# A change to a kernel

A Trainium2 kernel in raw Bass for eight cores. Each change is traced through the code before it is run; then its result is given, and at the end why.

## The inputs

From the reference program:

~~~python
D_MODEL = 2048
BATCH = 4
SEQ = 4096
DEPTH = 1
N_BRANCH = 2
BRANCH_WIDTH = 2048
GMLP_WIDTH = BRANCH_WIDTH
GMLP_GROUPS = 8
GMLP_GROUP_DIM = GMLP_WIDTH // GMLP_GROUPS
GMLP_CHUNK = 128
SSD_WIDTH = BRANCH_WIDTH
SSD_HEAD_DIM = 64
SSD_HEADS = SSD_WIDTH // SSD_HEAD_DIM
SSD_GROUPS = 8
SSD_HEADS_PER_GROUP = SSD_HEADS // SSD_GROUPS
SSD_STATE = 128
SSD_CONV = 4
SSD_CHUNK = 128
SSD_CONV_DIM = SSD_WIDTH + 2 * SSD_GROUPS * SSD_STATE
SSD_NORM_GROUP = SSD_WIDTH // SSD_GROUPS
IN_PROJ_DIM = 3 * GMLP_WIDTH + SSD_WIDTH + SSD_CONV_DIM + SSD_HEADS + N_BRANCH * D_MODEL
EPS = 1e-5
kernel_name = "hybrid_gmlp_ssd_gated_merge"
def setup_inputs(seed: int = 0) -> dict:
    key = jax.random.key(seed)
    ks = jax.random.split(key, 17)
    nrm = jax.random.normal
    x = nrm(ks[0], (BATCH, SEQ, D_MODEL), jnp.float32)
    norm_w = 1.0 + 0.02 * nrm(ks[1], (DEPTH, D_MODEL), jnp.float32)
    w_in = nrm(ks[2], (DEPTH, D_MODEL, IN_PROJ_DIM), jnp.float32) * D_MODEL ** -0.5
    b_gate = 0.02 * nrm(ks[3], (DEPTH, N_BRANCH, D_MODEL), jnp.float32)
    ln_v_w = 1.0 + 0.02 * nrm(ks[4], (DEPTH, GMLP_WIDTH), jnp.float32)
    ln_v_b = 0.02 * nrm(ks[5], (DEPTH, GMLP_WIDTH), jnp.float32)
    w_spatial = nrm(ks[6], (DEPTH, GMLP_GROUPS, GMLP_CHUNK, GMLP_CHUNK), jnp.float32) * GMLP_CHUNK ** -0.5
    b_spatial = 1.0 + 0.1 * nrm(ks[7], (DEPTH, GMLP_GROUPS, GMLP_CHUNK), jnp.float32)
    conv_w = jax.random.uniform(ks[8], (DEPTH, SSD_CONV, SSD_CONV_DIM), jnp.float32, -1.0, 1.0) * SSD_CONV ** -0.5
    conv_b = 0.02 * nrm(ks[9], (DEPTH, SSD_CONV_DIM), jnp.float32)
    dt0 = jnp.exp(jax.random.uniform(ks[10], (DEPTH, SSD_HEADS), jnp.float32, np.log(1e-3), np.log(1e-1)))
    dt_bias = dt0 + jnp.log(-jnp.expm1(-dt0))
    a_log = jnp.log(jax.random.uniform(ks[11], (DEPTH, SSD_HEADS), jnp.float32, 1.0, 16.0))
    d_skip = 1.0 + 0.1 * nrm(ks[12], (DEPTH, SSD_HEADS), jnp.float32)
    ssm_norm_w = 1.0 + 0.02 * nrm(ks[13], (DEPTH, SSD_WIDTH), jnp.float32)
    w_branch = nrm(ks[14], (DEPTH, N_BRANCH, BRANCH_WIDTH, D_MODEL), jnp.float32) * BRANCH_WIDTH ** -0.5
    w_out = nrm(ks[15], (DEPTH, D_MODEL, D_MODEL), jnp.float32) * D_MODEL ** -0.5
    final_norm_w = 1.0 + 0.02 * nrm(ks[16], (D_MODEL,), jnp.float32)
    return {"x": x, "norm_w": norm_w, "w_in": w_in, "b_gate": b_gate, "ln_v_w": ln_v_w, "ln_v_b": ln_v_b,
            "w_spatial": w_spatial, "b_spatial": b_spatial, "conv_w": conv_w, "conv_b": conv_b,
            "dt_bias": dt_bias, "a_log": a_log, "d_skip": d_skip, "ssm_norm_w": ssm_norm_w,
            "w_branch": w_branch, "w_out": w_out, "final_norm_w": final_norm_w}
~~~

## The kernel

This version passes the check below. Parts that the changes do not touch are left out, as marked.

~~~python
import numpy as np
from contextlib import ExitStack
import concourse.bass as bass
import concourse.mybir as mybir
from concourse.bass_utils import run_bass_kernel_spmd
F32 = mybir.dt.float32
BF16 = mybir.dt.bfloat16
AF = mybir.ActivationFunctionType
ALU = mybir.AluOpType
D = 2048
E = 2048
O1, O2, O3, O4 = 2048, 4096, 6144, 8192
OB = O4 + 2048
OC = OB + 1024
O5 = O4 + 4096
O6 = O5 + 32
EPS = 1e-5
NSLOT = 8
NXT = 3
NRS = 8
NCV = 3
NCA = 4
C_NW, C_LNW, C_LNB, C_CW, C_CB, C_SNW, C_BG, C_FW, C_DS, C_FLAG = 0, 16, 32, 48, 176, 208, 224, 256, 272, 288
NCOL = 289
NBLK = 176
# ... lines 26 to 43 left out
def is_main(p):
    return p >= 4
def pass_start(p):
    return 24.0 * p if p < 4 else 97.0 + 176.0 * (p - 4)
class Plan:
    def __init__(self):
        self.items = []
    def put(self, beat, *unit):
        self.items.append((beat, len(self.items), unit))
    def order(self):
        return [u for _, _, u in sorted(self.items)]
def conv_block(pl, t, p, n, i, silu):
    pl.put(t, "pj", p, n, i)
    pl.put(t + 1.05, "ev", p, n, i)
    pl.put(t + 1.3, "tp", p, n, i)
    pl.put(silu, "si", p, n, i)
# ... lines 60 to 80 left out
def plan_norm(pl, p, t_sq, step_sq, t_sc, step_sc):
    for k in range(16):
        pl.put(t_sq + k * step_sq, "sq", p, k)
        if p > 4:
            pl.put(t_sq + 0.6 + k * step_sq, "na", "x", p, k)
        if p <= 4 or k == 15:
            pl.put(t_sq + 1.2 + k * step_sq, "nx", p, k)
        pl.put(t_sc + k * step_sc, "sc", p, k)
    pl.put(t_sq + 1.3 + 15 * step_sq, "rs", p)
def plan_main(pl, p):
# ... lines 91 to 99 left out
    for cb in range(16):
# ... lines 101 to 108 left out
    for g in range(8):
# ... lines 110 to 126 left out
        pl.put(t + 7.4, "hb", p, g, 0)
        pl.put(t + 8.8, "hb", p, g, 1)
        pl.put(t + 9.0, "hb", p, g, 2)
        pl.put(t + 10.4, "hb", p, g, 3)
        pl.put(t + 7.9, "cb", p, g)
        pl.put(t + 8.2, "cm", p, g)
        for hl in range(4):
            pl.put(t + 9.2 + 0.5 * hl, "sg", p, g, hl)
            pl.put(t + 9.5 + 0.5 * hl, "re", p, g, hl)
        for j in range(2):
            pl.put(t + 11.2 + 0.01 * j, "eb", p, g, j)
        pl.put(t + 12.0, "ex", p, g)
        pl.put(t + 13.2, "yf", p, g)
        pl.put(t + 13.4, "yt", p, g)
        pl.put(t + 13.5, "sm", p, g)
        pl.put(t + 16.2, "yd", p, g)
        pl.put(t + 16.4, "yu", p, g)
        pl.put(t + 18.3, "ys", p, g)
# ... lines 145 to 167 left out
        pl.put(b - 2.7, "db", p)
        pl.put(b - 2.6, "dw", p)
        pl.put(b - 1.3, "dx", p)
        pl.put(b - 1.2, "de", p)
        pl.put(b + 0.9, "ac", p)
        pl.put(b + 1.0, "at", p)
    else:
        pl.put(b + 0.6, "da", p)
        pl.put(b + 0.8, "dt", p)
        pl.put(b + 2.6, "db", p)
        pl.put(b + 2.8, "dw", p)
        pl.put(b + 4.2, "dx", p)
        pl.put(b + 5.9, "de", p)
        pl.put(b + 0.2, "fh")
        pl.put(b + 5.0, "fH")
        pl.put(b + 4.6, "ac", p)
        pl.put(b + 4.7, "at", p)
def make_schedule():
    pl = Plan()
    plan_norm(pl, 0, -20.0, 0.5, -9.0, 0.5)
    pl.put(0.1, "su")
    pl.put(8.6, "k0", 0)
    pl.put(8.7, "k0", 1)
    pl.put(10.0, "kc")
    for p in range(4):
        plan_prefix(pl, p)
    for p in range(4, 8):
        plan_main(pl, p)
    for beat, _, u in sorted(pl.items):
        if u[0] == "sc" and u[1] < 4:
            pl.put(beat + 0.3, "xl", u[1] + 1, u[2])
        if u[0] == "sq" and u[1] > 4:
            pl.put(pass_start(u[1] - 1) + 98.2 + 2 * u[2], "xs", u[1], u[2])
        if u[0] == "ev" and u[2] == "o":
            b, d = pass_start(u[1]), u[3]
            pl.put(b + 130.0 + 4 * d if d < NRS else b + 161.5 + d - NRS, "xr", u[1], d)
    return pl.order(), {u: beat for beat, _, u in pl.items}
SCHED, BEAT = make_schedule()
CONVS = [u[1:] for u in SCHED if u[0] == "ev" and u[2] in ("x", "B", "C")]
CONV_AT = {v: i for i, v in enumerate(CONVS)}
WEIGHTS = []
# ... lines 209 to 213 left out
W_AT = {w: i for i, w in enumerate(WEIGHTS)}
def weight_given_back(w):
    p, name, i = w
    if name == "v":
        return ("vv", p, i // 4, 3)
    return ("pj", p, name, i)
def bank_given_back(u):
# ... lines 221 to 230 left out
    if k == "tr":
        return ("xd" if is_main(a[0]) else "xe",) + a
    if k == "st":
        return ("Hn", a[0], a[1], 2 * a[2] + 1 if is_main(a[0]) else 0)
    if k in ("nx", "nf", "da"):
        return ({"nx": "rq", "nf": "fq", "da": "d5"}[k], a[0])
    return ({"ch": "hoc", "vv": "bn", "mx": "mk", "k0": "rsw", "ac": "at1", "cb": "cm", "sg": "re", "eb": "E2",
             "yf": "yt", "yd": "yu", "yn": "ye"}[k],) + a
def released_by(u):
    k, a = u[0], u[1:]
    if k == "eb":
        return ("ex",) + a[:2]
    if k == "st":
        return ("hc", a[0], a[1], 2 * a[2] + 1 if is_main(a[0]) else 0)
    return ({"pj": "ev", "vv": "v1", "mx": "mk", "cb": "cm", "sg": "re", "yn": "ye", "ac": "at", "tr": "tv", "ch": "cx"}.get(k, k),) + a
LATE = {"tr": 0.9, "st": 0.7, "sg": 0.3, "vv": 0.4, "mx": 0.4}
def given_back_beat(u):
    return BEAT[released_by(u)] + LATE.get(u[0], 0.0)
def bank_plan():
    held, at, free = {}, {}, {}
    for u in SCHED:
        k = u[0]
        if k in ("pj", "ch", "vv", "mx", "k0", "ac", "cb", "sg", "eb", "yn", "tr", "st"):
            banks = [min((0, 1, 2, 3, 4, 7), key=lambda b: given_back_beat(held[b]) if b in held else -100.0)]
        elif k in ("yf", "yd"):
            banks = [5, 6]
        elif k == "nf" or k == "nx" and u[2] == (0 if u[1] <= 4 else 15):
            banks = [5]
        elif k == "da":
            banks = [6]
        else:
            continue
        at[u], free[u] = banks[0], []
        for b in banks:
            if b in held and bank_given_back(held[b]) not in free[u]:
                free[u].append(bank_given_back(held[b]))
            held[b] = u
    return at, free
BANK, BANK_FREE = bank_plan()
class Signals:
    def __init__(self, nc, es, known):
        self.nc, self.es, self.known = nc, es, known
        self.sems, self.value, self.count = {}, {}, {}
    def sem(self, kind):
        if kind not in self.sems:
            self.sems[kind] = self.es.enter_context(self.nc.semaphore("s_" + kind))
        return self.sems[kind]
    def on(self, kind, *key, by=1):
        n = self.value.get(kind, 0) + by
        self.value[kind] = n
        self.count[(kind,) + key] = n
        return self.sem(kind), by
    def at(self, kind, *key):
        return self.sem(kind), (self.known[(kind,) + key] if self.known else 1)
def build_program():
    known = {}
    for _ in range(2):
        nc, known = _build(known)
    return nc
def _build(known):
    nc = bass.Bass("TRN2", target_bir_lowering=False)
    x_all = nc.dram_tensor("x_all", [8, 128, 8192], F32, kind="ExternalInput").ap()
    wn = nc.dram_tensor("wn", [NBLK, 128, 2048], F32, kind="ExternalInput").ap()
    wdt_d = nc.dram_tensor("wdt", [128, 512], F32, kind="ExternalInput").ap()
    cols_d = nc.dram_tensor("cols", [128, NCOL], F32, kind="ExternalInput").ap()
    rows_d = nc.dram_tensor("rows", [128, 64], F32, kind="ExternalInput").ap()
    bsb_d = nc.dram_tensor("bsb", [128, 1024], F32, kind="ExternalInput").ap()
    wst_d = nc.dram_tensor("wst", [128, 1024], F32, kind="ExternalInput").ap()
    out_d = nc.dram_tensor("out", [4, 128, 8192], F32, kind="ExternalOutput").ap()
    with ExitStack() as es:
        sg = Signals(nc, es, known)
        on, at = sg.on, sg.at
        def sb(name, shape, dt):
            return es.enter_context(nc.sbuf_tensor("sb_" + name, shape, dt))
# ... lines 305 to 308 left out
        mg = vm[:].rearrange("p (k t) -> p k t", k=16)
# ... lines 310 to 313 left out
        cols = sb("cols", [128, NCOL], F32)
        rows = sb("rows", [128, 64], F32)
        ident = sb("ident", [128, 128], BF16)
        tri = sb("tri", [128, 128], BF16)
        ones = sb("ones", [128, 128], BF16)
        mask = sb("mask", [128, 128], F32)
        pick = sb("pick", [128, 32], BF16)
        pick64 = sb("pick64", [128, 32, 64], BF16)
        WgT = sb("WgT", [128, 8, 128], BF16)
        Kc = sb("Kc", [128, 16, 128], F32)
        hlast = sb("hlast", [128, 16, 4], BF16)
        wdt = sb("wdt", [128, 16, 32], BF16)
        negA = sb("negA", [128, 32], F32)
        H = sb("H", [128, 8, 256], F32)
# ... lines 328 to 340 left out
        scT = sb("scT", [128, 4, 512], BF16)
        dec = sb("dec", [128, 4, 512], F32)
        gat = dec[:].rearrange("p (a h) t -> p a h t", h=2)
        e2 = sb("e2", [128, 2, 512], F32)
        yac = sb("yac", [128, 2, 512], F32)
        yrs = sb("yrs", [128, 512], F32)
        acT = sb("acT", [128, 512], BF16)
        cbs = sb("cbs", [128, 512], F32)
        gz = sb("gz", [128, 2, 512], F32)
        gmx = sb("gmx", [128, 512], F32)
        acr = gmx
        xrs = sb("xrs", [128, 512], F32)
        dtt = sb("dtt", [128, 4, 32], F32)
        adt = sb("adt", [128, 4, 32], F32)
        adt_hi = sb("adt_hi", [128, 4, 4, 32], BF16)
        adt_lo = sb("adt_lo", [128, 4, 4, 32], BF16)
        acum = sb("acum", [128, 4, 32], F32)
        aend = sb("aend", [128, 4, 32], F32)
        w2 = sb("w2", [128, 4, 32], F32)
        edec = sb("edec", [128, 4, 32], F32)
        dtmp = sb("dtmp", [128, 4, 32], F32)
        vst = sb("vst", [128, 4, 4, 6], F32)
        mv = sb("mv", [128, 4, 2], F32)
        vrs = sb("vrs", [128, 2, 4], F32)
        ps = es.enter_context(nc.psum_tensor("ps", [128, 4096], F32))
        fout = [e2[:, 0, :], e2[:, 1, :], yac[:, 0, :], yac[:, 1, :]]
        frs = yrs
        def fo_place(p, d):
            return homes[d] if p == 7 else fout[d % 4]
        def fo_by_pool(p, d):
            return p == 7 and d % 3 == 2
# ... lines 372 to 382 left out
        def pb(b, lo=0, hi=512):
            return ps[:, b * 512 + lo:b * 512 + hi]
        def trbank(b):
            return pb(b).bitcast(BF16)[:, 0:768].rearrange("p (c n) -> p c n", c=2)
        y2 = ps[:, 5 * 512:7 * 512]
        def hT(p):
            return hT1 if p in (1, 3) else hT0
        def bc(ap, n):
            return ap.unsqueeze(len(ap.shape)).broadcast_to(list(ap.shape) + [n])
        dtb_bc = rows[:, 0:32].unsqueeze(1).broadcast_to([128, 4, 32])
        negA_bc = negA[:].unsqueeze(1).broadcast_to([128, 4, 32])
        def wview(w):
            return ring[:, W_AT[w] % NSLOT, :]
        def xtile(u):
            return homes[u[2]] if u[1] > 4 else xnew[:, u[2], :]
        def back2(p, g):
            return (p, g - 2) if g >= 2 else (p - 1, 6 + g)
        def back1(p, g):
            return (p, g - 1) if g else (p - 1, 7)
        def sync(e):
# ... lines 403 to 409 left out
            for u in SCHED:
# ... lines 411 to 415 left out
                elif u[0] == "xs":
# ... lines 417 to 421 left out
                    if k % 2 == 0:
                        e.wait_ge(*at("pj", p - 1, "g0", k // 2))
                    e.dma_start(out=homes[k], in_=x_all[p][:, k * 512:(k + 1) * 512]).then_inc(*on("xl%d" % k, p, by=16))
                elif u[0] == "xr":
                    _, p, d = u
                    if d == 0:
                        e.wait_ge(*at("ga", p, 15))
                    if d < NRS:
                        e.wait_ge(*at("pj", p, "g0", 8 + d))
                    else:
                        e.wait_ge(*at("xn", p, d - NRS))
                    e.dma_start(out=residual[d % NRS], in_=x_all[p][:, d * 512:(d + 1) * 512]).then_inc(
                        *on("xr%d" % (d % NRS), p, d, by=16))
                elif u[0] == "fo":
                    _, p, d = u
                    e.wait_ge(*at("fp" if fo_by_pool(p, d) else "fo", p, d))
                    e.dma_start(out=out_d[p - 4][:, d * 512:(d + 1) * 512], in_=fo_place(p, d)).then_inc(
                        *on("out%d" % (d % 4), p, d, by=16))
            for d in range(12, 16):
                e.wait_ge(*at("out%d" % (d % 4), 7, d))
        def gpsimd(e):
            def load(i):
                p, name, n = WEIGHTS[i]
                if i >= NSLOT:
                    e.wait_ge(*at(*weight_given_back(WEIGHTS[i - NSLOT])))
                e.dma_start(out=ring[:, i % NSLOT, :], in_=wn[block_of(name, n)]).then_inc(
                    *on("w%d" % (i % NSLOT), WEIGHTS[i], by=16))
            e.memset(ones[:], 1.0).then_inc(*on("const", "ones"))
            for i in range(NSLOT):
                if i < 2:
# ... lines 452 to 482 left out
        def tensor(e):
            def bank(u):
                for ev in BANK_FREE[u]:
                    e.wait_ge(*at(*ev))
                return BANK[u]
            def weights_here(w):
                e.wait_ge(*at("w%d" % (W_AT[w] % NSLOT), w))
                return wview(w)
            e.wait_ge(*at("const", "ones"))
            for u in SCHED:
# ... lines 493 to 575 left out
                elif k == "db":
                    _, p = u
                    if p == 0:
                        e.wait_ge(*at("const", "tri"))
                    e.wait_ge(*at("d4", p))
                    for c in range(4):
                        for lhs, o in ((tri, 128), (ones, 256)):
                            e.matmul(pb(6, o + c * 32, o + c * 32 + 32), lhsT=lhs[:], rhs=adt_hi[:, c, 0, :],
                                     start=True, stop=False)
                            m = e.matmul(pb(6, o + c * 32, o + c * 32 + 32), lhsT=lhs[:], rhs=adt_lo[:, c, 0, :],
                                         start=False, stop=True)
                    m.then_inc(*on("db", p))
                elif k == "ac":
                    _, p = u
                    b = bank(u)
                    e.wait_ge(*at("d4", p))
                    for c in range(4):
                        o = pb(b, c * 128, (c + 1) * 128)
                        for src, first in ((adt_hi, True), (adt_lo, False)):
                            m = e.matmul(o, lhsT=src[:, c, :, :].rearrange("p r h -> p (r h)"), rhs=tri[:],
                                         start=first, stop=not first)
                    m.then_inc(*on("ac", p))
                elif k == "tr":
                    _, p, g, q = u
                    par = g % 2
                    trb = trbank(bank(u))
                    if p == 0 and g == 0:
                        e.wait_ge(*at("const", "ident"))
                    e.wait_ge(*at("si", p, "B", g))
                    for c in (2 * q, 2 * q + 1):
# ... lines 606 to 608 left out
                        m = e.transpose(trb[:, c % 2, 256:384], BTg[:, par, cs], ident[:])
                    m.then_inc(*on("tr", p, g, q))
                elif k == "st":
                    _, p, g, q = u
# ... lines 613 to 618 left out
                    else:
                        e.wait_ge(*at("xe", p, g, 1))
                        for c in range(4):
                            m = e.matmul(pb(b, 0, 256), lhsT=btok[:, c, :], rhs=xdec[:, c, :], start=(c == 0), stop=(c == 3))
                    m.then_inc(*on("st", p, g, q))
                elif k == "cb":
                    _, p, g = u
                    par = g % 2
                    b = bank(u)
                    e.wait_ge(*at("si", p, "C", g))
                    for c in range(4):
                        cs = slice(c * 128, (c + 1) * 128)
                        m = e.matmul(pb(b, c * 128, (c + 1) * 128), lhsT=BTg[:, par, cs], rhs=CTg[:, par, cs],
                                     start=True, stop=True)
                    m.then_inc(*on("cb", p, g))
                elif k == "sg":
                    _, p, g, hl = u
                    h = 4 * g + hl
                    b = bank(u)
                    if p == 4 and h == 0:
                        e.wait_ge(*at("c_pick"))
                    if h == 0:
                        e.wait_ge(*at("at3", p))
                    e.matmul(pb(b), lhsT=pick[:, h:h + 1].broadcast_to([128, 128]), rhs=acT[:], start=True, stop=True).then_inc(
                        *on("sg", p, g, hl))
                elif k == "eb":
                    _, p, g, j = u
                    h = 4 * g + 2 * j
                    b = bank(u)
                    e.matmul(pb(b), lhsT=pick64[:, h:h + 2, :].rearrange("p h n -> p (h n)"), rhs=acT[:], start=True, stop=True).then_inc(
                        *on("eb", p, g, j))
                elif k == "yf":
                    _, p, g = u
                    par = g % 2
                    bank(u)
                    e.wait_ge(*at("hb", p, g, 3))
                    for c in range(4):
# ... lines 656 to 660 left out
                elif k == "yd":
                    _, p, g = u
                    bank(u)
                    e.wait_ge(*at("sm", p, g))
                    e.wait_ge(*at("xd", p, g, 1))
                    for c in range(4):
# ... lines 667 to 688 left out
        def scalar(e):
            for u in SCHED:
# ... lines 691 to 815 left out
                elif k == "si":
# ... lines 817 to 823 left out
                    if old[0] >= 0:
                        e.wait_ge(*at("tr", *old, 1))
                    if old[0] >= 4:
                        if n == "C":
# ... lines 828 to 830 left out
                        else:
                            e.wait_ge(*at("yu", *old))
                    e.activation(out=dst, in_=cacc[:, CONV_AT[v] % NCA, :], func=AF.Silu).then_inc(*on("si", *v))
                elif k == "at":
                    _, p = u
                    e.wait_ge(*at("ac", p))
                    if p > 4:
                        e.wait_ge(*at("eb", p - 1, 7, 1))
                    e.copy(out=acT[:], in_=pb(BANK[("ac", p)])).then_inc(*on("at0", p))
                elif k == "hb":
                    _, p, g, c = u
                    if c:
                        e.wait_ge(*at("Hn", p, g, c - 1))
                    else:
                        e.wait_ge(*(at("Hflag") if p == 4 else at("Hn", p - 1, g, 3)))
                        if back2(p, g)[0] >= 4:
                            e.wait_ge(*at("yf", *back2(p, g)))
                        if g == 0 and p > 4:
                            e.wait_ge(*at("nf", p - 1))
                    e.copy(out=Hbf[:, g % 2, c, :], in_=H[:, g, :]).then_inc(*on("hb", p, g, c))
                elif k == "re":
                    _, p, g, hl = u
                    e.wait_ge(*at("sg", p, g, hl))
                    if g:
                        e.wait_ge(*at("sm", p, g - 1))
                    elif p > 4:
                        e.wait_ge(*at("mg", p - 1, 15))
                    if g == 0 and hl == 0:
                        e.wait_ge(*at("d5", p))
                    b = BANK[("sg", p, g, hl)]
                    for c in range(4):
                        m = e.activation(out=dec[:, hl, c * 128:(c + 1) * 128], in_=pb(b, c * 128, (c + 1) * 128), func=AF.Relu,
                                         bias=acum[:, c, 4 * g + hl:4 * g + hl + 1], scale=-1.0)
                    m.then_inc(*on("re", p, g, hl))
                elif k == "ex":
                    _, p, g = u
                    if g:
                        e.wait_ge(*at("yv", p, g - 1))
                    elif p > 4:
                        e.wait_ge(*at("out0", p - 1, 12))
                        e.wait_ge(*at("out1", p - 1, 13))
                    for j in range(2):
                        e.wait_ge(*at("eb", p, g, j))
                        e.activation(out=e2[:, j, :], in_=pb(BANK[("eb", p, g, j)]), func=AF.Exp).then_inc(
                            *on("E2", p, g, j))
                    e.wait_ge(*at("re", p, g, 3))
                    e.activation(out=dec[:], in_=dec[:], func=AF.Exp, scale=-1.0).then_inc(*on("ex", p, g))
                elif k == "ys":
                    _, p, g = u
                    e.wait_ge(*at("yg", p, g))
                    e.wait_ge(*(at("yn", p, g - 1) if g else at("nx", 4, 15) if p == 4 else at("nf", p - 1)))
                    e.activation(out=sqp[:], in_=yac[:], func=AF.Square).then_inc(*on("ys", p, g))
                elif k == "ye":
                    _, p, g = u
                    e.wait_ge(*at("yn", p, g))
                    if g:
                        e.wait_ge(*at("yo", p, g - 1, 1))
# ... lines 888 to 918 left out
        def vector(e):
            for u in SCHED:
                k = u[0]
                if k == "sc":
                    _, p, kc = u
                    e.wait_ge(*at("xl%d" % u[2], u[1]))
                    if kc == 0:
# ... lines 926 to 928 left out
                        elif p > 4:
                            e.wait_ge(*at("pj", p - 1, "g1", 15))
                        elif p >= 2:
                            e.wait_ge(*at("pj", p - 2, "B", 7))
                    e.scalar_tensor_tensor(out=hT(p)[:, kc, :], in0=xtile(u), scalar=cols[:, C_NW + kc:C_NW + kc + 1],
                                           in1=xrs[:], op0=ALU.mult, op1=ALU.mult).then_inc(*on("hT", p, kc))
                elif k == "su":
                    e.wait_ge(*at("kws"))
                    e.tensor_copy(out=WgT[:], in_=ws32).then_inc(*on("wg0"))
                    e.wait_ge(*at("const", "ident"))
                    e.tensor_tensor(out=pick[:], in0=ident[:, 0:32], in1=ident[:, 64:96], op=ALU.add).then_inc(*on("c_pick0"))
                    e.wait_ge(*at("c_pick0"))
                    e.tensor_tensor(out=pick[:], in0=pick[:], in1=ident[:, 96:128], op=ALU.add).then_inc(*on("c_pick1"))
                    e.wait_ge(*at("c_pick1"))
                    e.tensor_copy(out=pick64[:], in_=bc(pick[:], 64)).then_inc(*on("c_pick"))
                elif k == "na":
                    _, what, p, i = u
                    src = sqp[:, i % 2, :] if what == "x" else fsq[i % 4]
                    last = 15 if what == "x" else 13
                    if 0 < i <= last:
                        e.wait_ge(*at("sqp" if what == "x" else "fsq", p, i))
                        if i > 1:
                            e.wait_ge(*at("na", what, p, i - 1))
                        e.tensor_tensor(out=nacc[what], in0=nacc[what], in1=src, op=ALU.add).then_inc(*on("na", what, p, i))
                    if i == last:
                        e.wait_ge(*at("na", what, p, i))
                        e.tensor_copy(out=sqp[:, 0, :], in_=nacc[what]).then_inc(*on("nh0", what, p))
                        e.wait_ge(*at("nh0", what, p))
                        e.tensor_tensor(out=sqp[:, 1, :], in0=nacc[what], in1=sqp[:, 0, :], op=ALU.subtract).then_inc(
                            *on("nh", what, p))
                elif k == "kc":
# ... lines 960 to 965 left out
                elif k == "dt":
# ... lines 967 to 971 left out
                    else:
                        e.wait_ge(*at("krows"))
                    e.tensor_tensor(out=dtmp[:], in0=p6, in1=dtb_bc, op=ALU.add).then_inc(*on("d1", p))
                    e.wait_ge(*at("d3", p))
                    if p == 0:
                        e.tensor_scalar(out=negA[:], in0=negA[:], scalar1=-1.0, scalar2=None, op0=ALU.mult).then_inc(
                            *on("negA"))
                        e.wait_ge(*at("negA"))
                    e.tensor_tensor(out=adt[:], in0=dtt[:], in1=negA_bc, op=ALU.mult).then_inc(*on("d3b", p))
                    e.wait_ge(*at("d3b", p))
                    if p > 4:
                        e.wait_ge(*at("ac", p - 1))
                    elif p:
                        e.wait_ge(*at("db", p - 1))
                    adt4 = adt[:].unsqueeze(2).broadcast_to([128, 4, 4, 32])
                    e.tensor_copy(out=adt_hi[:], in_=adt4).then_inc(*on("d3c", p))
                    e.wait_ge(*at("d3c", p))
                    e.tensor_tensor(out=adt_lo[:], in0=adt4, in1=adt_hi[:], op=ALU.subtract).then_inc(*on("d4", p))
                elif k == "dw":
                    _, p = u
                    e.wait_ge(*at("d5", p))
                    if not is_main(p):
                        for c in (2, 1, 0):
                            if c < 2:
                                e.wait_ge(*at("de%d" % (c + 1), p))
                            e.tensor_tensor(out=aend[:, c, :], in0=aend[:, c, :], in1=aend[:, c + 1, :],
                                            op=ALU.add).then_inc(*on("de%d" % c, p))
                        e.wait_ge(*at("de0", p))
                    e.tensor_tensor(out=dtmp[:], in0=aend[:], in1=acum[:], op=ALU.subtract).then_inc(*on("d6", p))
                elif k == "dx":
                    _, p = u
# ... lines 1003 to 1015 left out
                elif k == "ev":
# ... lines 1017 to 1035 left out
                    elif n == "o":
                        e.wait_ge(*at("pj", p, n, i))
                        e.wait_ge(*at("xr%d" % (i % NRS), p, i))
                        if i == 0:
                            e.wait_ge(*at("pj", p, "b1", 15))
                        e.tensor_tensor(out=xnew[:, i, :], in0=residual[i % NRS], in1=pb(b), op=ALU.add).then_inc(*on("xn", p, i))
                elif k == "tp":
                    v = u[1:]
# ... lines 1044 to 1047 left out
                    for t in (0, 1, 2):
                        if t:
                            e.wait_ge(*at("ct%d" % (t - 1), *v))
                        e.scalar_tensor_tensor(out=cacc[:, m % NCA, :], in0=xpre[:, m % NCV, t:t + 512],
                                               scalar=cols[:, C_CW + 32 * t + ci:C_CW + 32 * t + ci + 1],
                                               in1=cacc[:, m % NCA, :], op0=ALU.mult, op1=ALU.add).then_inc(
                            *on("ct" if t == 2 else "ct%d" % t, *v))
                elif k == "at":
                    _, p = u
                    e.wait_ge(*at("at0", p))
                    if p > 4:
                        e.wait_ge(*at("ga", p - 1, 15))
                    b = BANK[("ac", p)] * 512
                    e.tensor_tensor(out=acr[64:128, :], in0=ps[64:128, b:b + 512], in1=acT[64:128, :],
                                    op=ALU.subtract).then_inc(*on("at1", p))
                    e.wait_ge(*at("at1", p))
                    e.tensor_copy(out=acT[64:128, :], in_=acr[64:128, :]).then_inc(*on("at2", p))
                    e.wait_ge(*at("at2", p))
                    e.tensor_tensor(out=acT[96:128, :], in0=acr[96:128, :], in1=acT[96:128, :], op=ALU.subtract).then_inc(
                        *on("at3", p))
                elif k == "tv":
                    _, p, g, q = u
                    cq = slice(2 * q, 2 * q + 2)
                    hg = slice(4 * g, 4 * g + 4)
                    old = back1(p, g)
                    trb = trbank(BANK[("tr", p, g, q)])
                    xtk = trb[:, :, 0:256].rearrange("p c (h n) -> p c h n", h=4)
                    e.wait_ge(*at("tr", p, g, q))
                    if g == 0:
                        e.wait_ge(*at("d8", p))
                    if old[0] >= 0:
                        e.wait_ge(*at("st", *old, q if is_main(old[0]) else 0))
                    e.tensor_copy(out=btok[:, cq, :], in_=trb[:, :, 256:384]).then_inc(*on("bt", p, g, q))
                    e.tensor_tensor(out=xdec[:, cq, :].rearrange("p c (h n) -> p c h n", h=4), in0=xtk,
# ... lines 1082 to 1112 left out
                    e.tensor_tensor(out=H[:, g, :], in0=H[:, g, :], in1=pb(BANK[("st", p, g, c // 2)], c % 2 * 256, c % 2 * 256 + 256),
                                    op=ALU.add).then_inc(*on("Hn", p, g, c))
                elif k == "cm":
                    _, p, g = u
                    e.wait_ge(*at("cb", p, g))
                    if p == 4 and g == 0:
                        e.wait_ge(*at("const", "mask"))
                    if g:
                        e.wait_ge(*at("sm", p, g - 1))
                    elif p > 4:
                        e.wait_ge(*at("sm", p - 1, 7))
                    e.tensor_tensor(out=cbs[:].rearrange("p (c t) -> p c t", c=4),
                                    in0=pb(BANK[("cb", p, g)]).rearrange("p (c t) -> p c t", c=4),
                                    in1=mask[:].unsqueeze(1).broadcast_to([128, 4, 128]), op=ALU.mult).then_inc(
                        *on("cm", p, g))
                elif k == "yt":
                    _, p, g = u
                    e.wait_ge(*at("yf", p, g))
                    e.wait_ge(*at("E2", p, g, 1))
                    e2f = e2[:].rearrange("p j t -> p (j t)")
                    e.tensor_tensor(out=e2f, in0=e2f, in1=y2, op=ALU.mult).then_inc(*on("yt", p, g))
                elif k == "sm":
                    _, p, g = u
                    e.wait_ge(*at("ex", p, g))
                    e.wait_ge(*at("cm", p, g))
                    if g:
                        e.wait_ge(*at("yd", p, g - 1))
                    elif p > 4:
                        e.wait_ge(*at("yd", p - 1, 7))
                    e.tensor_tensor(out=scT[:], in0=dec[:], in1=cbs[:].unsqueeze(1).broadcast_to([128, 4, 512]),
                                    op=ALU.mult).then_inc(*on("sm", p, g))
                elif k == "yu":
                    _, p, g = u
# ... lines 1146 to 1181 left out
                elif k == "nv":
# ... lines 1183 to 1193 left out
                    e.wait_ge(*at("n4", p))
                    e.wait_ge(*at("v1", p, 3, 3))
                    for c in range(4):
                        e.tensor_scalar(out=vn[:, c, :], in0=vn[:, c, :], scalar1=vrs[:, 0, c:c + 1],
                                        scalar2=vrs[:, 1, c:c + 1], op0=ALU.mult, op1=ALU.add).then_inc(*on("vn", p, c))
                elif k == "mk":
                    _, p, cb = u
                    b = BANK[("mx", p, cb)]
                    e.wait_ge(*at("mx", p, cb))
                    if cb == 0:
                        e.wait_ge(*(at("Kc", 15) if p == 4 else at("fo", p - 1, 15)))
                        e.wait_ge(*at("at3", p))
                    if cb or p > 4:
                        e.wait_ge(*at("ga", *((p, cb - 1) if cb else (p - 1, 15))))
                    else:
                        e.wait_ge(*at("hT", 4, 15))
                    e.scalar_tensor_tensor(out=gmx[:].rearrange("p (c t) -> p c t", c=4),
                                           in0=pb(b).rearrange("p (c t) -> p c t", c=4),
                                           scalar=cols[:, C_LNW + cb:C_LNW + cb + 1],
                                           in1=Kc[:, cb, :].unsqueeze(1).broadcast_to([128, 4, 128]),
                                           op0=ALU.mult, op1=ALU.add).then_inc(*on("mk", p, cb))
                    e.wait_ge(*at("mk", p, cb))
                    e.wait_ge(*at("gm", p, cb))
                    e.tensor_tensor(out=yT[:, cb, :], in0=gz[:, cb % 2, :], in1=gmx[:], op=ALU.mult).then_inc(*on("ga", p, cb))
                elif k == "fo" and not fo_by_pool(*u[1:]):
                    _, p, d = u
# ... lines 1220 to 1233 left out
def _blk(W, c0, n=128):
    w = W[:, c0:c0 + n].reshape(16, 128, n).transpose(1, 0, 2)
    return np.ascontiguousarray(w).reshape(128, 16 * n)
def _col(v):
    v = np.asarray(v, np.float32)
    return v.reshape(-1, 128).T
# ... lines 1240 to 1281 left out
def _xtiles(xb, t0):
    seg = xb[t0:t0 + 2048]
    a = seg.reshape(4, 512, 16, 128).transpose(0, 3, 2, 1)
    return np.ascontiguousarray(a).reshape(4, 128, 8192)
_NC_CACHE = {}
# ... lines 1287 to 1311 left out
~~~

## The check

Each version is built for the chip and then run in the instruction-level simulator with its race detector on. The run must end, and the outputs must be finite and agree with the reference within bounds. A version can fail by a data race, a semaphore race, a deadlock, NaN or inf, wrong values, a read of memory that it has not written, or a refusal by the build. The simulator fills memory that was never written with NaN and refuses most reads of bytes that still belong to an earlier tile. The race detector takes semaphore waits and drains, with what follows from them, as order. Queue order serves between TensorE's matmuls and transposes, except in the row-tile case below; on another engine it does not order a compute instruction's write after an earlier compute instruction's read, whatever the distance. It also counts as data races, when nothing orders them, two engines on one PSUM bank and 32-partition quadrant, reads included; two matmuls from different row tiles of one tiling mode into one bank and quadrant; and two Pool instructions in which different Q7 cores both read or both write the same 16 partitions, the cores being counted from each operand's start partition. A wait on an engine's compute instruction covers its earlier compute instructions. Most reads of SBUF or PSUM bytes last written under another tensor's name are refused, padding included.

## Change 1, to the kernel above

~~~diff
--- before.py
+++ after.py
@@ -130,12 +130,11 @@
         pl.put(t + 10.4, "hb", p, g, 3)
         pl.put(t + 7.9, "cb", p, g)
         pl.put(t + 8.2, "cm", p, g)
+        pl.put(t + 2.8 if g or p > 4 else t + 6.0, "br", p, g)
+        pl.put(t + 7.6, "ee", p, g)
         for hl in range(4):
-            pl.put(t + 9.2 + 0.5 * hl, "sg", p, g, hl)
-            pl.put(t + 9.5 + 0.5 * hl, "re", p, g, hl)
-        for j in range(2):
-            pl.put(t + 11.2 + 0.01 * j, "eb", p, g, j)
-        pl.put(t + 12.0, "ex", p, g)
+            pl.put(t + 8.3 + 0.7 * hl, "re", p, g, hl)
+        pl.put(t + 11.4, "ex", p, g)
         pl.put(t + 13.2, "yf", p, g)
         pl.put(t + 13.4, "yt", p, g)
         pl.put(t + 13.5, "sm", p, g)
@@ -171,6 +170,7 @@
         pl.put(b - 1.2, "de", p)
         pl.put(b + 0.9, "ac", p)
         pl.put(b + 1.0, "at", p)
+        pl.put(b + 1.1, "as", p)
     else:
         pl.put(b + 0.6, "da", p)
         pl.put(b + 0.8, "dt", p)
@@ -182,6 +182,7 @@
         pl.put(b + 5.0, "fH")
         pl.put(b + 4.6, "ac", p)
         pl.put(b + 4.7, "at", p)
+        pl.put(b + 4.8, "as", p)
 def make_schedule():
     pl = Plan()
     plan_norm(pl, 0, -20.0, 0.5, -9.0, 0.5)
@@ -234,23 +235,21 @@
         return ("Hn", a[0], a[1], 2 * a[2] + 1 if is_main(a[0]) else 0)
     if k in ("nx", "nf", "da"):
         return ({"nx": "rq", "nf": "fq", "da": "d5"}[k], a[0])
-    return ({"ch": "hoc", "vv": "bn", "mx": "mk", "k0": "rsw", "ac": "at1", "cb": "cm", "sg": "re", "eb": "E2",
+    return ({"ch": "hoc", "vv": "bn", "mx": "mk", "k0": "rsw", "ac": "at0", "cb": "cm",
              "yf": "yt", "yd": "yu", "yn": "ye"}[k],) + a
 def released_by(u):
     k, a = u[0], u[1:]
-    if k == "eb":
-        return ("ex",) + a[:2]
     if k == "st":
         return ("hc", a[0], a[1], 2 * a[2] + 1 if is_main(a[0]) else 0)
-    return ({"pj": "ev", "vv": "v1", "mx": "mk", "cb": "cm", "sg": "re", "yn": "ye", "ac": "at", "tr": "tv", "ch": "cx"}.get(k, k),) + a
-LATE = {"tr": 0.9, "st": 0.7, "sg": 0.3, "vv": 0.4, "mx": 0.4}
+    return ({"pj": "ev", "vv": "v1", "mx": "mk", "cb": "cm", "yn": "ye", "ac": "at", "tr": "tv", "ch": "cx"}.get(k, k),) + a
+LATE = {"tr": 0.9, "st": 0.7, "vv": 0.4, "mx": 0.4}
 def given_back_beat(u):
     return BEAT[released_by(u)] + LATE.get(u[0], 0.0)
 def bank_plan():
     held, at, free = {}, {}, {}
     for u in SCHED:
         k = u[0]
-        if k in ("pj", "ch", "vv", "mx", "k0", "ac", "cb", "sg", "eb", "yn", "tr", "st"):
+        if k in ("pj", "ch", "vv", "mx", "k0", "ac", "cb", "yn", "tr", "st"):
             banks = [min((0, 1, 2, 3, 4, 7), key=lambda b: given_back_beat(held[b]) if b in held else -100.0)]
         elif k in ("yf", "yd"):
             banks = [5, 6]
@@ -291,6 +290,7 @@
     nc = bass.Bass("TRN2", target_bir_lowering=False)
     x_all = nc.dram_tensor("x_all", [8, 128, 8192], F32, kind="ExternalInput").ap()
     wn = nc.dram_tensor("wn", [NBLK, 128, 2048], F32, kind="ExternalInput").ap()
+    acd = nc.dram_tensor("acd", [4, 32, 512], F32, kind="Internal").ap()
     wdt_d = nc.dram_tensor("wdt", [128, 512], F32, kind="ExternalInput").ap()
     cols_d = nc.dram_tensor("cols", [128, NCOL], F32, kind="ExternalInput").ap()
     rows_d = nc.dram_tensor("rows", [128, 64], F32, kind="ExternalInput").ap()
@@ -317,8 +317,6 @@
         tri = sb("tri", [128, 128], BF16)
         ones = sb("ones", [128, 128], BF16)
         mask = sb("mask", [128, 128], F32)
-        pick = sb("pick", [128, 32], BF16)
-        pick64 = sb("pick64", [128, 32, 64], BF16)
         WgT = sb("WgT", [128, 8, 128], BF16)
         Kc = sb("Kc", [128, 16, 128], F32)
         hlast = sb("hlast", [128, 16, 4], BF16)
@@ -344,16 +342,15 @@
         e2 = sb("e2", [128, 2, 512], F32)
         yac = sb("yac", [128, 2, 512], F32)
         yrs = sb("yrs", [128, 512], F32)
-        acT = sb("acT", [128, 512], BF16)
+        acT = sb("acT", [32, 512], F32)
         cbs = sb("cbs", [128, 512], F32)
         gz = sb("gz", [128, 2, 512], F32)
         gmx = sb("gmx", [128, 512], F32)
-        acr = gmx
         xrs = sb("xrs", [128, 512], F32)
         dtt = sb("dtt", [128, 4, 32], F32)
         adt = sb("adt", [128, 4, 32], F32)
-        adt_hi = sb("adt_hi", [128, 4, 4, 32], BF16)
-        adt_lo = sb("adt_lo", [128, 4, 4, 32], BF16)
+        adt_hi = sb("adt_hi", [128, 4, 32], BF16)
+        adt_lo = sb("adt_lo", [128, 4, 32], BF16)
         acum = sb("acum", [128, 4, 32], F32)
         aend = sb("aend", [128, 4, 32], F32)
         w2 = sb("w2", [128, 4, 32], F32)
@@ -432,6 +429,22 @@
                         e.wait_ge(*at("xn", p, d - NRS))
                     e.dma_start(out=residual[d % NRS], in_=x_all[p][:, d * 512:(d + 1) * 512]).then_inc(
                         *on("xr%d" % (d % NRS), p, d, by=16))
+                elif u[0] == "as":
+                    _, p = u
+                    e.wait_ge(*at("at0", p))
+                    e.dma_start(out=acd[p - 4], in_=acT[:]).then_inc(*on("as", p, by=16))
+                elif u[0] == "br":
+                    _, p, g = u
+                    if g:
+                        e.wait_ge(*at("sm", p, g - 1))
+                    else:
+                        e.wait_ge(*at("as", p))
+                        if p > 4:
+                            e.wait_ge(*at("mg", p - 1, 15))
+                        else:
+                            e.wait_ge(*at("Kc", 15))
+                    e.dma_start(out=dec[:], in_=acd[p - 4][4 * g:4 * g + 4].unsqueeze(0).broadcast_to([128, 4, 512])).then_inc(
+                        *on("br", p, g, by=16))
                 elif u[0] == "fo":
                     _, p, d = u
                     e.wait_ge(*at("fp" if fo_by_pool(p, d) else "fo", p, d))
@@ -580,9 +593,9 @@
                     e.wait_ge(*at("d4", p))
                     for c in range(4):
                         for lhs, o in ((tri, 128), (ones, 256)):
-                            e.matmul(pb(6, o + c * 32, o + c * 32 + 32), lhsT=lhs[:], rhs=adt_hi[:, c, 0, :],
+                            e.matmul(pb(6, o + c * 32, o + c * 32 + 32), lhsT=lhs[:], rhs=adt_hi[:, c, :],
                                      start=True, stop=False)
-                            m = e.matmul(pb(6, o + c * 32, o + c * 32 + 32), lhsT=lhs[:], rhs=adt_lo[:, c, 0, :],
+                            m = e.matmul(pb(6, o + c * 32, o + c * 32 + 32), lhsT=lhs[:], rhs=adt_lo[:, c, :],
                                          start=False, stop=True)
                     m.then_inc(*on("db", p))
                 elif k == "ac":
@@ -590,9 +603,9 @@
                     b = bank(u)
                     e.wait_ge(*at("d4", p))
                     for c in range(4):
-                        o = pb(b, c * 128, (c + 1) * 128)
+                        o = ps[0:32, b * 512 + c * 128:b * 512 + (c + 1) * 128]
                         for src, first in ((adt_hi, True), (adt_lo, False)):
-                            m = e.matmul(o, lhsT=src[:, c, :, :].rearrange("p r h -> p (r h)"), rhs=tri[:],
+                            m = e.matmul(o, lhsT=src[:, c, :], rhs=tri[:],
                                          start=first, stop=not first)
                     m.then_inc(*on("ac", p))
                 elif k == "tr":
@@ -631,22 +644,6 @@
                         m = e.matmul(pb(b, c * 128, (c + 1) * 128), lhsT=BTg[:, par, cs], rhs=CTg[:, par, cs],
                                      start=True, stop=True)
                     m.then_inc(*on("cb", p, g))
-                elif k == "sg":
-                    _, p, g, hl = u
-                    h = 4 * g + hl
-                    b = bank(u)
-                    if p == 4 and h == 0:
-                        e.wait_ge(*at("c_pick"))
-                    if h == 0:
-                        e.wait_ge(*at("at3", p))
-                    e.matmul(pb(b), lhsT=pick[:, h:h + 1].broadcast_to([128, 128]), rhs=acT[:], start=True, stop=True).then_inc(
-                        *on("sg", p, g, hl))
-                elif k == "eb":
-                    _, p, g, j = u
-                    h = 4 * g + 2 * j
-                    b = bank(u)
-                    e.matmul(pb(b), lhsT=pick64[:, h:h + 2, :].rearrange("p h n -> p (h n)"), rhs=acT[:], start=True, stop=True).then_inc(
-                        *on("eb", p, g, j))
                 elif k == "yf":
                     _, p, g = u
                     par = g % 2
@@ -835,8 +832,9 @@
                     _, p = u
                     e.wait_ge(*at("ac", p))
                     if p > 4:
-                        e.wait_ge(*at("eb", p - 1, 7, 1))
-                    e.copy(out=acT[:], in_=pb(BANK[("ac", p)])).then_inc(*on("at0", p))
+                        e.wait_ge(*at("as", p - 1))
+                    b = BANK[("ac", p)] * 512
+                    e.copy(out=acT[:], in_=ps[0:32, b:b + 512]).then_inc(*on("at0", p))
                 elif k == "hb":
                     _, p, g, c = u
                     if c:
@@ -848,31 +846,29 @@
                         if g == 0 and p > 4:
                             e.wait_ge(*at("nf", p - 1))
                     e.copy(out=Hbf[:, g % 2, c, :], in_=H[:, g, :]).then_inc(*on("hb", p, g, c))
-                elif k == "re":
-                    _, p, g, hl = u
-                    e.wait_ge(*at("sg", p, g, hl))
-                    if g:
-                        e.wait_ge(*at("sm", p, g - 1))
-                    elif p > 4:
-                        e.wait_ge(*at("mg", p - 1, 15))
-                    if g == 0 and hl == 0:
-                        e.wait_ge(*at("d5", p))
-                    b = BANK[("sg", p, g, hl)]
-                    for c in range(4):
-                        m = e.activation(out=dec[:, hl, c * 128:(c + 1) * 128], in_=pb(b, c * 128, (c + 1) * 128), func=AF.Relu,
-                                         bias=acum[:, c, 4 * g + hl:4 * g + hl + 1], scale=-1.0)
-                    m.then_inc(*on("re", p, g, hl))
-                elif k == "ex":
+                elif k == "ee":
                     _, p, g = u
                     if g:
                         e.wait_ge(*at("yv", p, g - 1))
                     elif p > 4:
                         e.wait_ge(*at("out0", p - 1, 12))
                         e.wait_ge(*at("out1", p - 1, 13))
+                    e.wait_ge(*at("br", p, g))
                     for j in range(2):
-                        e.wait_ge(*at("eb", p, g, j))
-                        e.activation(out=e2[:, j, :], in_=pb(BANK[("eb", p, g, j)]), func=AF.Exp).then_inc(
-                            *on("E2", p, g, j))
+                        for r in range(2):
+                            m = e.activation(out=e2[64 * r:64 * r + 64, j, :], in_=dec[64 * r:64 * r + 64, 2 * j + r, :], func=AF.Exp)
+                    m.then_inc(*on("E2", p, g))
+                elif k == "re":
+                    _, p, g, hl = u
+                    if g == 0 and hl == 0:
+                        e.wait_ge(*at("d5", p))
+                    for c in range(4):
+                        cs = slice(c * 128, (c + 1) * 128)
+                        m = e.activation(out=dec[:, hl, cs], in_=dec[:, hl, cs], func=AF.Relu,
+                                         bias=acum[:, c, 4 * g + hl:4 * g + hl + 1], scale=-1.0)
+                    m.then_inc(*on("re", p, g, hl))
+                elif k == "ex":
+                    _, p, g = u
                     e.wait_ge(*at("re", p, g, 3))
                     e.activation(out=dec[:], in_=dec[:], func=AF.Exp, scale=-1.0).then_inc(*on("ex", p, g))
                 elif k == "ys":
@@ -935,12 +931,6 @@
                 elif k == "su":
                     e.wait_ge(*at("kws"))
                     e.tensor_copy(out=WgT[:], in_=ws32).then_inc(*on("wg0"))
-                    e.wait_ge(*at("const", "ident"))
-                    e.tensor_tensor(out=pick[:], in0=ident[:, 0:32], in1=ident[:, 64:96], op=ALU.add).then_inc(*on("c_pick0"))
-                    e.wait_ge(*at("c_pick0"))
-                    e.tensor_tensor(out=pick[:], in0=pick[:], in1=ident[:, 96:128], op=ALU.add).then_inc(*on("c_pick1"))
-                    e.wait_ge(*at("c_pick1"))
-                    e.tensor_copy(out=pick64[:], in_=bc(pick[:], 64)).then_inc(*on("c_pick"))
                 elif k == "na":
                     _, what, p, i = u
                     src = sqp[:, i % 2, :] if what == "x" else fsq[i % 4]
@@ -983,10 +973,9 @@
                         e.wait_ge(*at("ac", p - 1))
                     elif p:
                         e.wait_ge(*at("db", p - 1))
-                    adt4 = adt[:].unsqueeze(2).broadcast_to([128, 4, 4, 32])
-                    e.tensor_copy(out=adt_hi[:], in_=adt4).then_inc(*on("d3c", p))
+                    e.tensor_copy(out=adt_hi[:], in_=adt[:]).then_inc(*on("d3c", p))
                     e.wait_ge(*at("d3c", p))
-                    e.tensor_tensor(out=adt_lo[:], in0=adt4, in1=adt_hi[:], op=ALU.subtract).then_inc(*on("d4", p))
+                    e.tensor_tensor(out=adt_lo[:], in0=adt[:], in1=adt_hi[:], op=ALU.subtract).then_inc(*on("d4", p))
                 elif k == "dw":
                     _, p = u
                     e.wait_ge(*at("d5", p))
@@ -1052,19 +1041,6 @@
                                                scalar=cols[:, C_CW + 32 * t + ci:C_CW + 32 * t + ci + 1],
                                                in1=cacc[:, m % NCA, :], op0=ALU.mult, op1=ALU.add).then_inc(
                             *on("ct" if t == 2 else "ct%d" % t, *v))
-                elif k == "at":
-                    _, p = u
-                    e.wait_ge(*at("at0", p))
-                    if p > 4:
-                        e.wait_ge(*at("ga", p - 1, 15))
-                    b = BANK[("ac", p)] * 512
-                    e.tensor_tensor(out=acr[64:128, :], in0=ps[64:128, b:b + 512], in1=acT[64:128, :],
-                                    op=ALU.subtract).then_inc(*on("at1", p))
-                    e.wait_ge(*at("at1", p))
-                    e.tensor_copy(out=acT[64:128, :], in_=acr[64:128, :]).then_inc(*on("at2", p))
-                    e.wait_ge(*at("at2", p))
-                    e.tensor_tensor(out=acT[96:128, :], in0=acr[96:128, :], in1=acT[96:128, :], op=ALU.subtract).then_inc(
-                        *on("at3", p))
                 elif k == "tv":
                     _, p, g, q = u
                     cq = slice(2 * q, 2 * q + 2)
@@ -1128,7 +1104,7 @@
                 elif k == "yt":
                     _, p, g = u
                     e.wait_ge(*at("yf", p, g))
-                    e.wait_ge(*at("E2", p, g, 1))
+                    e.wait_ge(*at("E2", p, g))
                     e2f = e2[:].rearrange("p j t -> p (j t)")
                     e.tensor_tensor(out=e2f, in0=e2f, in1=y2, op=ALU.mult).then_inc(*on("yt", p, g))
                 elif k == "sm":
@@ -1202,7 +1178,6 @@
                     e.wait_ge(*at("mx", p, cb))
                     if cb == 0:
                         e.wait_ge(*(at("Kc", 15) if p == 4 else at("fo", p - 1, 15)))
-                        e.wait_ge(*at("at3", p))
                     if cb or p > 4:
                         e.wait_ge(*at("ga", *((p, cb - 1) if cb else (p - 1, 15))))
                     else:
~~~

### Trace

1. Hunks in order.
- `plan_main`: removes "sg" and "eb"; adds "br" at t+2.8 (t+6.0 for p=4, g=0) and "ee" at t+7.6; "re" moves to t+8.3+0.7·hl, "ex" to t+11.4.
- Pass-start hunks of `plan_main`: "as" at b+1.1 or b+4.8, after "at".
- Bank plan: "sg" and "eb" no longer take banks; "ac" is given back by "at0".
- DRAM: `acd` [4, 32, 512] F32, Internal.
- SBUF: `pick`, `pick64`, `acr` go; `acT` becomes [32, 512] F32; `adt_hi`/`adt_lo` become [128, 4, 32].
- sync queue: "as" stores `acT` into `acd`; "br" loads `dec` with a broadcast; new semaphores "as" and "br".
- tensor: "db" uses the new adt shape; "ac" writes PSUM partitions 0:32; "sg" and "eb" are removed.
- scalar: "at" copies 32 partitions; "ee" reads `dec` and writes `e2`; "re" works in place in `dec`; "ex" loses its `e2` half.
- vector: pick building and "at" are removed, adt copies are simpler, "yt" waits for `E2` without j, "mk" loses its "at3" wait.

2. Shapes of "ac". The output is `ps[0:32, b*512 + c*128: ...]`, lhsT `src[:, c, :]` is [128, 32], rhs `tri` is [128, 128]. That makes 32×128 per chunk and 4 chunks fill one 2 KiB bank. For each c the hi matmul starts and the lo matmul follows at once, so the next chunk's start clears bits only after chunk c is complete. "at" copies `ps[0:32, b:b+512]` to `acT`, ScalarE reading PSUM as fp32. All legal.

3. Is the "ac" bank handed back too early? The next holder waits for "at0", incremented by the copy that is now the only reader. The former second reader, `acr[64:128, :]` on VectorE, is removed. Closed by `m.then_inc(*on("ac", p))` and the wait on it before the copy.

4. `acT` and `acd`. Pass 4: "at0" is incremented, sync waits for it and stores `acd[0]`. Pass 5: `e.wait_ge(*at("as", p - 1))` holds the copy until the store has its full 16. Values of "as" are 16, 32, 48, 64 for p=4..7, and store p+1 can start only after store p is complete, so no increments of two stores mix. "br" at g=0 waits for "as" before reading `acd[p - 4]`; later g follow on the same queue behind that wait. The read after the DRAM write is ordered by the completion count, as the Trainium skill requires in its DMA page.

5. Values. Head 4g+hl lands in `dec[:, hl, :]` on all 128 partitions. For j=0, r=0 "ee" takes partitions 0:64 of head 0; r=1 takes partitions 64:128 of head 1; j=1 gives heads 2 and 3. The old `pick64[:, h:h+2, :]` with h=4g+2j gave the same layout. "re" forms relu(acum − L) with `scale=-1.0`, as before, and "ex" forms exp(−·). No wrong value appears if order holds. In and out partitions of each "ee" instruction match and start at 0 or 64.

6. Who may still use `dec` when "br" writes it? For g=1 the last accesses are "ex"(p,0) on ScalarE and "sm"(p,0) on VectorE; sync waits for "sm"(p,0), which itself waits for "ex". For g=7 the wait is on "sm"(p,6). For g=0, p=5, `gat` is a view of `dec` and the wait is on "mg"(4,15), the same event the old "re" took. For p=4 the wait is on Kc 15; the earlier users are in left-out lines, so nothing more is said.

7. Is "br" a semaphore race? Increments come in lots of 16; load (p,g+1) waits for "sm"(p,g), which waits for "ex"(p,g), behind "ee"(p,g), which waited for "br"(p,g). So within a pass one load is in flight. At pass changes the order runs through "mg"(p−1,15), whose producers are partly left out.

8. `e2`. "ee" waits for "yv"(p,g−1) or, for g=0 and p>4, for out0/12 and out1/13, the stores that read `e2[:, 0]` and `e2[:, 1]`. These are the waits "ex" had. `E2` is incremented by the fourth activation and "yt" waits for it; that wait covers the three earlier ones. Closed.

9. Deadlock? "br"(p,g) waits for "sm"(p,g−1), which needs only "br"(p,g−1), "cm" and "yd". The beats of t are in left-out lines of `plan_main`, so the sync order cannot be fully checked; no printed line shows a cycle.

10. Now the ScalarE neighbours on `dec`. For p=4, g=0: "ee" at t+7.6 issues four reads, the first being `in_=dec[0:64, 0, :]`. "re" hl=0 at t+8.3 issues `out=dec[:, 0, 0:128]`, a write over bytes of that read. What stands between them? In "re" the only wait is `if g == 0 and hl == 0: e.wait_ge(*at("d5", p))`. d5 comes from VectorE or ScalarE work on `acum`, planned at the pass's start, and follows nothing in "ee". For g=1..7 "re" has no wait at all.

11. Could another wait cover "ee"? `E2` is waited for only by VectorE's "yt" at t+13.4. "hb"(p,g,0) at t+7.4 is ahead of "ee"; "hb"(p,g,1) at t+8.8 waits for Hn(p,g,0), after "re" hl=0. "ex" waits for "re"(p,g,3), after all the writes. Cover would need a ScalarE instruction issued between t+7.6 and t+8.3 whose signal comes back before "re"; none is printed, and it would have to exist in all 32 groups. The check states that queue order outside TensorE does not order a write after an earlier read. The old code met this by taking inputs of "re" from PSUM, and elsewhere it waits for its own reads: "mk" waits for "ga", "cm" waits for "sm".

12. Same question for the rest of `dec`: "re" hl=1 writes `dec[:, 1, :]`, read by "ee" with j=0, r=1; hl=2 and hl=3 likewise. "re" itself reads and writes the same slice inside one instruction, and "ex" after it is ordered by its wait. Of the four write/read pairs per group, that of hl=0 stays open.

13. Removed waits. "mk" lost "at3", which guarded the alias `acr = gmx`; the alias is gone. "re" lost "sm"(p,g−1), now carried by "br" through "ee", whose wait precedes "re" on ScalarE. The adt copy still waits for "ac"(p−1), the last reader of `adt_hi`. Nothing else opens.

14. Weighing: operand shapes, values, DRAM round trip and bank returns hold. The fault met first is the ScalarE write of `dec` by "re" after the ScalarE read by "ee" with no wait on `E2`, present from p=4, g=0 onward. The forecast is that the race detector reports a write-after-read on `dec`; what could overturn it is an ordering chain in left-out ScalarE lines.

Verdict before the run: it fails with a data race (chance of passing: 12 in 100).

### Result

The version failed with a data race.

~~~text
RaceCondition: Single-core race (core 0)
WRITE(sb_dec) without proper synchronization with prior op READ(sb_dec) which is Activation instruction #631, but this WRITE is only synchronized with Activation instructions through #624.
Prior Instruction I-20795 : ACT Activation out=[dt.float32@sb_e2_set:[[1024, 64], [1, 512]]] in=[dt.float32@sb_dec_set:[[2048, 64], [1, 512]], 0, 1, 0] func=ActivationFunctionType.Exp 
Current Instruction I-20803 : ACT Activation out=[dt.float32@sb_dec_set:[[2048, 128], [1, 128]]] in=[dt.float32@sb_dec_set:[[2048, 128], [1, 128]], dt.float32@sb_acum_set:[[128, 128], [1, 1]], -1, 0] func=ActivationFunctionType.Relu 
~~~

## Trying a fix

Step 10 found it. The READ, Activation #631 (I-20795), is an "ee" Exp on 64 partitions; the WRITE, I-20803, is a "re" Relu, synchronized only through #624. "re" must wait for `E2`; at hl=0 that one wait also covers the slices named in step 12.

~~~diff
--- before.py
+++ after.py
@@ -861,4 +861,6 @@
                 elif k == "re":
                     _, p, g, hl = u
+                    if hl == 0:
+                        e.wait_ge(*at("E2", p, g))
                     if g == 0 and hl == 0:
                         e.wait_ge(*at("d5", p))
~~~

`E2` rises at the fourth "ee" activation, so its wait covers all four reads of `dec` before any of the four "re" units writes, in every group. "ee" is planned at t+7.6 and "re" starts at t+8.3 on the same queue, so the wait adds no cycle. No count or space changes. The remaining risk is an order in left-out lines that rested on the removed "sg", "eb" or "at3" waits, or on the new DMA round trip. Chance of passing: 70 in 100.

The patched version passed the check.

The patched version passed, which confirms the missing order before the in-place Relu writes; it was not run on a chip. The patch cures the fault and keeps the whole change. It orders slightly more than the first write needs: of the bytes that "ee" reads, "re" at hl=0 writes only those of the first Exp, yet it now waits for all four. No other place to mend shows in the printed lines. The removed "sg", "eb" and "at3" waits brought no second report.

## Why change 1 failed

The deciding rule is in the check's text: on an engine other than TensorE, queue order does not order a write after an earlier read. Before the change "re" and the `e2` half of "ex" took their inputs from PSUM, so no ScalarE instruction of the group read `dec` before "re" filled it, and `at("sm", p, g - 1)` or `at("mg", p - 1, 15)` covered the earlier users in every group but the first of pass 4, where "re" had neither wait.

Whether a chip is harmed is not settled. The Trainium skill's ScalarE page says back-to-back ACTIVATEs overlap by about 93 ns, and its VectorE page measures a same-engine read-after-write hazard, but neither result is for a write after a read. Not run on a chip.

The trace in hindsight. Steps 10 and 11 decided it, and they hold.

A false step. Step 9 says "sm"(p,g−1) "needs only" "br"(p,g−1), "cm" and "yd". It also needs "ex", whose chain takes in `at("yv", p, g - 1)` of "ee" (or out0 and out1 at g=0 in later passes) and `at("d5", p)`.

Steps 6, 7 and 9 leaned on left-out lines. The patched version, which adds only the "E2" wait, settles the doubts about deadlock, the semaphores and the first load of `dec` as far as the simulator goes.

To carry over. When a change makes an instruction on an engine other than TensorE write bytes that an earlier instruction of the same engine reads, look for an order between the two. It may be a wait on the reader's semaphore, a wait on a later compute instruction of that engine, a chain of waits through another engine, or a drain. This checker does not take queue order for it. An activation changed from a PSUM source to work in place in SBUF is one such case.
